# A change to a kernel

A Trainium2 kernel in raw Bass. Each change is traced through the code before it is run; then its result is given, and at the end why.

## The inputs

From the reference program:

~~~python
D_MODEL = 1024
BATCH = 1
SEQ = 256
DEPTH = 2
N_MIXERS = 2
N_HEADS = 8
HEAD_DIM = D_MODEL // N_HEADS
DIFF_HALF = HEAD_DIM // 2
MOBA_BLOCK = 256
MOBA_TOPK = 3
Q_BLOCK = 128
D_FF = -(-8 * D_MODEL // (3 * 256)) * 256
N_BUCKETS = 32
MAX_EXACT = N_BUCKETS // 2
MAX_DISTANCE = 2048
N_MOBA_LAYERS = (DEPTH + 1) // 2
N_DIFF_LAYERS = DEPTH // 2
RMS_EPS = 1e-6
NEG_INF = -1e30
DEPTH_2 = 1
N_MIXERS_2 = 3
CONF_CONV_WIDTH = 31
POOL_WINDOWS = (2, 4, 8, 16)
POOL_GROUPS = len(POOL_WINDOWS)
POOL_GROUP_DIM = D_MODEL // POOL_GROUPS
SHORT_CONV_WIDTH = 3
FFN_CONV_WIDTH = 3
D_FF_2 = 2816
LN_EPS = 1e-5
N_A = (DEPTH_2 + N_MIXERS_2 - 1) // N_MIXERS_2
N_B = (DEPTH_2 + N_MIXERS_2 - 2) // N_MIXERS_2
N_C = (DEPTH_2 + N_MIXERS_2 - 3) // N_MIXERS_2
_drawn_inputs = setup_inputs
def setup_inputs(seed=0):
    out = dict(first_inputs(seed))
    for name, value in second_inputs(seed + 1).items():
        if name != "x":
            out[name + "_2"] = value
    return out
def setup_inputs(seed=0):
    import zlib
    import numpy as np
    out = dict(_drawn_inputs(seed))
    spreads = {}
    factors = {'mod_b_2': 2.814,
     'norm_pre_mix_2': 5.671,
     'norm_post_mix_2': 6.04,
     'norm_pre_ffn_2': 4.676,
     'norm_post_ffn_2': 6.213,
     'a_pw1_b_2': 8.0,
     'a_dw_b_2': 7.641,
     'a_ln_g_2': 5.156,
     'a_ln_b_2': 8.0,
     'a_pw2_b_2': 8.0,
     'f_dw_b_2': 8.0}
    for name, (base, spread) in spreads.items():
        noise = np.random.default_rng([zlib.crc32(name.encode()), seed]).standard_normal(out[name].shape)
        drawn = base * np.exp(spread * noise) if base else spread * noise
        out[name] = __import__('jax').numpy.asarray(drawn.astype(out[name].dtype))
    for name, factor in factors.items():
        out[name] = (out[name] * factor).astype(out[name].dtype)
    return out
~~~

## The kernel

This version passes the check below. Parts that the changes do not touch are left out, as marked.

~~~python
from contextlib import ExitStack
import concourse.bass as bass
from concourse import mybir
F32 = mybir.dt.float32
F32R = mybir.dt.float32r
ALU = mybir.AluOpType
ACT = mybir.ActivationFunctionType
AX = mybir.AxisListType
P = 128
S = 256
D = 1024
H = 8
KT = D // P
TT = S // P
FT = 22
FF = FT * P
CONV = 31
NP = 13
EPS, LN_EPS = 1e-6, 1e-5
LAMBDA_INIT = 0.8 - 0.6 * 0.7408182206817179
REL = 384
BLK = 512
NBLK = 6 * D // BLK
PADW = S + CONV - 1
LAST = 5
# ... lines 26 to 29 left out
USE = {0: (0, 0, 0, 0), 1: (4, 4, 4, 4), 2: (15, 15, 15, 4), 3: (19, 19, 19, 8),
       4: (30, 30, 30, 8), 5: (34, 34, 32, 10)}
ROWS = {0: 0, 1: 8, 2: 30, 3: 38, 5: 60}
STEPS = {1: 0, 3: 22, 4: 44, 5: 52}
HEADS = {0: 0, 2: 8}
NI_A, NI_F, NI_C = H // 2, FT // 2, KT // 2
def build(nc, x, c, rel_bias, ada_w, ada_b, norm_g, moba_w_qkv, moba_w_o, diff_w_qkv, diff_w_o,
# ... lines 37 to 40 left out
    with ExitStack() as ctx:
        def sb(name, shape, dt=F32):
            return ctx.enter_context(nc.sbuf_tensor(name, shape, dt))
        def sem(name):
            return ctx.enter_context(nc.semaphore(name))
        rel_rows = nc.dram_tensor("rel_rows", (H, P, REL), F32, kind="Internal").ap()
# ... lines 47 to 50 left out
        acc = sb("acc", [P, 6 * D])
# ... lines 52 to 55 left out
        head_bias = sb("head_bias", [P, H, REL])
# ... lines 57 to 66 left out
        ident = sb("ident", [P, P])
        ones = sb("ones", [P, P])
# ... lines 69 to 71 left out
        work = ctx.enter_context(nc.psum_tensor("work", [P, 4, 512], F32))
# ... lines 73 to 97 left out
        onehot = mix[0:32, 6 * P:6 * P + REL]
        relrow = mix[0:H, 6 * P + REL:6 * P + 2 * REL]
# ... lines 100 to 103 left out
        mhalf, eps2 = small[:, 12:13], small[:, 13:14]
# ... lines 105 to 110 left out
        lneps, ln_ms, ln_rs = small[:, 48:49], small[:, 50:52], small[:, 52:54]
        ld = [sem(f"unit_loaded{u}") for u in range(8)]
        hi = [sem(f"unit_hi{u}") for u in range(8)]
        lo = [sem(f"unit_lo{u}") for u in range(8)]
# ... lines 115 to 121 stand in the diff
        lam_loaded, lam_seq, lam_exp = sem("lam_loaded"), sem("lam_seq"), sem("lam_exp")
        b2_loaded, gain_loaded = sem("b2_loaded"), sem("gain_loaded")
        id_zero, consts = sem("id_zero"), sem("consts")
        par_T, cols_ready, csil_ready = sem("par_T"), sem("cols_ready"), sem("csil_ready")
# ... lines 126 to 130 left out
        mod_cols, mod_cols_used = sem("mod_cols"), sem("mod_cols_used")
        mod_ga, mod_gf = sem("mod_ga"), sem("mod_gf")
        mod_ga_used, mod_gf_used = sem("mod_ga_used"), sem("mod_gf_used")
        gate_done, act_done = sem("gate_done"), sem("act_done")
# ... lines 135 to 139 left out
        p_done, pT_mm, pT_ev = sem("p_done"), sem("pT_mm"), sem("pT_ev")
# ... lines 141 to 156 left out
        def sweep(eng, peel, n, s, body):
            for i in range(peel):
                body(i, True)
            end = n - 1 if s == LAST else n
            if end - peel > 1:
                with eng.Fori(peel, end) as i:
                    body(i, True)
            elif end > peel:
                body(peel, True)
            if s == LAST:
                body(n - 1, False)
# ... lines 168 to 174 left out
        def _(sp):
            def load(u, n, src):
# ... lines 177 to 181 left out
                sp.dma_start(dst, src).then_inc(ld[u], 16)
# ... lines 183 to 186 left out
            def unit(s, p, i, j):
                at = i * (2 * P) + j * P
                if s in (0, 2):
                    src = col_unit(qkv_w[s][0], at + p * D) if p < 3 else row_unit(o_w[s][0], at)
                elif s == 4:
                    src = col_unit(a_pw1_w_2[0], at + p * D)
                else:
                    src = col_unit(in_w[s], at + p * FF) if p < 2 else row_unit(out_w[s], at)
# ... lines 195 to 198 left out
            def ada_quarters(layer, b, ks):
                m8 = (b + NBLK * layer) * 8
                for k in ks:
                    need(sp, gemv, m8 + (2 * k - 6))
                    sp.dma_start(ada_raw[:, k, :, :],
                                 ada[layer][k * 2 * P:(k + 1) * 2 * P, bass.ds(b * BLK, BLK)]
                                 .rearrange("(k p) n -> p k n", p=P)).then_inc(ada_ld[k], 16)
            def ada_block(layer, b):
                ada_quarters(layer, b, range(4))
# ... lines 208 to 210 left out
            ada_block(0, 0)
            for p in range(3):
                ada_block(0, p + 1)
                units(0, (p,), 0, 0)
                units(0, (p,), 0, 1)
            for s in range(LAST + 1):
                more = s < LAST
                if s in (0, 2):
                    def attention_loads(i, j):
                        if isinstance(i, int) and i == NI_A:
                            if more:
                                units(s + 1, (0, 1), 0, j)
                            unit(s, 3, i - 1, j)
                            if more:
                                unit(s + 1, 2, 0, j)
                        else:
# ... lines 227 to 235 stand in the diff
                    attention_loads(NI_A, 1)
                elif s == 4:
                    with sp.Fori(1, NI_C) as i:
# ... lines 239 to 245 left out
                    if more:
                        units(5, (2,), 0, 0)
# ... lines 248 to 264 stand in the diff
                    ffn_loads(NI_F, 1)
                    if more:
                        if s == 1:
                            units(2, (2,), 0, 0)
                            units(2, (2,), 0, 1)
# ... lines 270 to 299 stand in the diff
                        else (norm_post_mix_2[0], norm_post_ffn_2[0]))
                for g, src in zip((Ga, Gf), post):
                    pool.dma_start(g[:], row(src)).then_inc(gain_loaded, 16)
                if layer == 2:
                    pool.dma_start(b2row, a_pw2_b_2[0:1, :]).then_inc(b2_loaded, 16)
            def rstd(ss, ms, rs, ss_done, ms_done, rs_done, at, t):
                pool.wait_ge(ss_done, at + 1)
# ... lines 307 to 313 stand in the diff
                    rstd(ssx, msx, rsx, ssx_done, msx_done, rsx_done, 2 * s + t, t)
# ... lines 315 to 321 stand in the diff
                            t = at % TT
                            pool.wait_ge(oss, i * 4 + at + 1)
                            pool.tensor_tensor(mso[:, t:t + 1], sso[:, t:t + 1], eps2, ALU.add).then_inc(oms, 1)
                            pool.wait_ge(oms, i * 4 + at + 1)
                            pool.tensor_tensor(rso[:, t:t + 1], mso[:, t:t + 1], mhalf, ALU.pow)\
                                .then_inc(ors, 1)
                    with pool.Fori(0, NI_A) as i:
                        head_rstd(i)
                if s == 4:
                    pool.wait_ge(lms_done, 1)
# ... lines 332 to 337 stand in the diff
                pe.wait_ge(lo[u], n + 1)
                for k in range(KT):
# ... lines 340 to 342 left out
                    for m, (w, h) in enumerate(((whi, h_hi), (whi, h_lo), (wlo, h_hi))):
                        mm = pe.matmul(dst, w[:, u, ws], h[:, k, :], start=(k == 0 and m == 0),
                                       stop=(k == KT - 1 and m == 2))
# ... lines 346 to 348 left out
            def row_product(a_h, a_l, u, n, first=False, end=False):
                pe.wait_ge(lo[u], n + 1)
                for t in range(TT):
                    ts = slice(t * P, (t + 1) * P)
                    for m, (a, w) in enumerate(((a_h, whi), (a_h, wlo), (a_l, whi))):
                        for f in range(2):
                            mm = pe.matmul(Y[:, 2 * t + f, :], a[:, ts], w[:, u, f * 512:(f + 1) * 512],
                                           start=(first and m == 0), stop=(end and m == 2))
                    if t == 0 and end:
                        mm.then_inc(y0_done, 1)
                mm.then_inc(used[u], 1)
            def mod_columns(s, layer, b0):
                for b in range(b0, b0 + 2 * D // BLK):
                    pe.wait_ge(gemv, 8 * (NBLK * layer + b + 1))
                    for n in range(BLK // P):
                        m, at = (b - b0) * (BLK // P) + n, b * BLK + n * P
                        mm = pe.matmul(mod_bank[s][:, m:m + 1], acc[:, at:at + P], ones[:, 0:1], start=True, stop=True)
                mm.then_inc(mod_cols, 1)
            def mod_first(layer):
                mod_columns(2 * layer, layer, 0)
            def mod_gate(base, done):
                for f in range(2):
                    mm = pe.matmul(work[:, 2 + f, :], ones[:], acc[:, base + f * BLK:base + (f + 1) * BLK],
                                   start=True, stop=True)
                mm.then_inc(done, 1)
# ... lines 374 to 382 stand in the diff
                if s == 0:
                    pe.wait_ge(cols_ready, len(PAR_ROWS) - 1)
                else:
# ... lines 386 to 392 stand in the diff
                        at = (k % 2) * S + t * P
                        mm = pe.transpose(work[:, k // 2, at:at + P], xs[:, t, k * P:(k + 1) * P], ident[:])
                        if t == TT - 1 and k % 2:
                            mm.then_inc(hT, 1)
            pe.wait_ge(consts, 5)
            for g, rows in enumerate(PAR_ROWS):
                if g == 0:
                    pe.wait_ge(c_loaded, 32)
                elif g == 1:
                    pe.wait_ge(par_loaded, 16 * 16)
                pe.transpose(par_bank[g][:, 0:rows], prow[0:rows, g, :],
                             ident[0:rows, 0:rows]).then_inc(par_T, 1)
            pe.wait_ge(rel_loaded, 48)
            pe.matmul(Y[0:H, 0, 0:REL], relt[:], onehot, start=True, stop=True).then_inc(rel_mm, 1)
            def attention(s):
                hb, rb, nb, nb3 = HEADS[s], ROWS[s], USE[s][0], USE[s][3]
                def head_out_T(T, n):
                    pe.wait_ge(osn, (T - hb) * 2 + 2)
                    pe.wait_ge(v_ev, n)
                    for t in range(TT):
                        mm = pe.transpose(work[:, 1, S + t * P:S + (t + 1) * P], osc[:, t * P:(t + 1) * P], ident[:])
                    mm.then_inc(oT_mm, 1)
# ... lines 415 to 420 left out
                def head_values(i, j):
                    pe.wait_ge(pT_ev, i * 2 + (hb + j + 1))
# ... lines 423 to 464 left out
                def w_o(i, j, first=False, end=False):
                    pe.wait_ge(alo, i * 2 + (rb + j + 1))
                    row_product(a_hi[:, j, :], a_lo[:, j, :], 6 + j, i + nb3, first, end)
                def step(i, j):
# ... lines 469 to 481 left out
                    elif not start:
                        head_values(i - 1, 1)
                    if not start:
                        w_o(i - 1, j, first=isinstance(i, int) and i == 1 and j == 0)
# ... lines 486 to 490 left out
                with pe.Fori(2, NI_A) as i:
                    step(i, 0)
                    step(i, 1)
                T = hb + H
                if s == 2:
                    head_out_T(T - 2, T // 2)
                probs_T(T - 1, more=False)
                pe.wait_ge(sb_done, H if s == 0 else 2 * H + HEADS[2])
# ... lines 499 to 512 stand in the diff
                    pe.wait_ge(alo, i * 2 + (rb + j + 1))
                    row_product(a_hi[:, j, :], a_lo[:, j, :], 4 + j, i + nb2, first, end)
                def step(i, j):
                    start = isinstance(i, int) and i == 0
                    before = i * 2 + j - 1
                    if not start:
                        if s == 5:
                            pe.wait_ge(cv_g, before)
                        else:
                            pe.wait_ge(gate_done, before + fb)
                    col_product(work[:, 2 * j, 0:S], j, i + nb, s if start and j == 0 else None)
                    if not start:
                        if s == 5:
                            pe.wait_ge(cv_u, before)
                        else:
                            pe.wait_ge(act_done, before + fb)
                    col_product(work[:, 2 * j + 1, 0:S], 2 + j, i + nb)
                    if j == 1:
                        down(i, 0, first=start)
                    elif not start:
                        down(i - 1, 1)
                def both(i, more):
# ... lines 535 to 544 stand in the diff
                    T = i * 2 + j
                    pe.wait_ge(ulo, T + 1)
# ... lines 547 to 553 left out
                def mean_sum(t, first=False, end=False):
                    pe.wait_ge(conv_done, t + 1)
                    mm = pe.matmul(Y[:, 2, 0:S], ones[:], convT[:, bass.ds(t, 1), :].rearrange("p a n -> p (a n)"),
                                   start=first, stop=end)
                    if end:
                        mm.then_inc(mean_mm, 1)
                def step(i, j):
                    start = isinstance(i, int) and i == 0
                    before = i * 2 + (j - 1 + fb)
                    if not start:
                        pe.wait_ge(act_done, before)
# ... lines 565 to 574 left out
                def both(i, more):
                    step(i, 0)
                    step(i, 1)
                sweep(pe, 2, NI_C, 4, both)
                conv(NI_C - 1, 1)
                mean_sum(KT - 2)
                mean_sum(KT - 1, end=True)
                for h in range(2):
                    pe.wait_ge(sq_done, h + 1)
                    for t in range(TT):
                        for k in range(4):
                            at = k * S + t * P
                            mm = pe.matmul(Y[:, 2 * t + 1, 0:1], xs[:, h, at:at + P], ones[:, 0:1],
                                           start=(h == 0 and k == 0), stop=(h == 1 and k == 3))
                mm.then_inc(var_mm, 1)
                mod_gate_a(2)
                pe.wait_ge(ln_dg, TT)
# ... lines 592 to 598 stand in the diff
                    for f in range(2):
                        pe.matmul(Y[:, 2 * t + f, :], ones[0:1, :], b2row[:, f * 512:(f + 1) * 512],
                                  start=True, stop=False)
                for k in range(KT):
                    r, j = k // 2, k % 2
# ... lines 604 to 609 stand in the diff
                    pe.wait_ge(csil_ready, 1)
                    mod_first(0)
                if s:
                    pe.wait_ge(x_ready, 2 * s)
                else:
                    pe.wait_ge(rel_row, 1)
                if s in (0, 2):
                    attention(s)
                elif s == 4:
# ... lines 619 to 622 left out
        def _(act):
            def prep(u, n):
                act.wait_ge(ld[u], n * 16 + 16)
                need(act, used[u], n)
                act.activation(whi[:, u, :], raw[:, u, :], ACT.Copy).then_inc(hi[u], 1)
# ... lines 628 to 635 left out
            def params(dst, src, s):
                act.dma_start(dst, src).then_inc(s, 16)
# ... lines 638 to 644 left out
            act.activation(csil[:], par_bank[0][:, 0:16], ACT.Silu).then_inc(csil_ready, 1)
# ... lines 646 to 653 left out
            params(prow[0:2 * FT, 3, :], rows(f_dw_w_2[0, 2:3]), par_loaded)
            params(prow[2 * FT:4 * FT, 3, :], rows(f_dw_b_2), par_loaded)
            params(prow[0:16 * KT, 4, :], rows(a_dw_w_2[0, 0:16]), par_loaded)
            params(prow[0:15 * KT, 5, :], rows(a_dw_w_2[0, 16:CONV]), par_loaded)
            params(relt[:], rel_bias, rel_loaded)
            params(onehot, bucket_onehot, rel_loaded)
            params(relrow, causal_fill, rel_loaded)
            params(lam_in, bass.AP(diff_lambda.tensor, diff_lambda.offset, [[0, P], [1, 256]]), lam_loaded)
# ... lines 662 to 668 left out
            for t in range(TT):
                act.wait_ge(rsx_done, t + 1)
# ... lines 671 to 684 stand in the diff
                act.wait_ge(mod_cols_used, s + 1)
                def scaled(b):
                    act.wait_ge(hT, 4 * s + b + 1)
                    for k in (2 * b, 2 * b + 1):
                        bank = work[:, b, (k % 2) * S:(k % 2 + 1) * S]
                        a = act.activation(bank, bank, ACT.Identity, scale=colA[:, k:k + 1],
                                           bias=colB[:, k:k + 1])
# ... lines 692 to 711 left out
            def attention(s):
                hb, rb, nb, nb3 = HEADS[s], ROWS[s], USE[s][0], USE[s][3]
                ne = 2 if s == 0 else 4
                def probs_T(T):
                    act.wait_ge(pT_mm, T + 1)
                    need(act, pv_mm, T)
                    act.activation(pT, work[:, 0, 0:3 * P], ACT.Copy).then_inc(pT_ev, 1)
                def out_hi(i, j):
                    if s == 0:
                        act.wait_ge(pv_mm, i * 2 + (hb + j + 1))
                        src, by = work[:, 1, 0:S], 1.0
                    else:
                        act.wait_ge(oT_mm, i * 2 + (j + 1))
                        src, by = work[:, 1, S:2 * S], subg
                    need(act, used[6 + j], i + nb3)
                    act.activation(a_hi[:, j, :], src, ACT.Copy, scale=by).then_inc(ahi, 1)
# ... lines 728 to 767 left out
                def both(i, more):
# ... lines 769 to 782 left out
            def gated(s):
                rb, fb, nb, nb2 = ROWS[s], STEPS[s], USE[s][0], USE[s][2]
                gate = gate_of[s]
                def step(i, j, more):
# ... lines 787 to 791 left out
                    if not start:
                        act.wait_ge(act_done, F - 1)
                    if s == 5:
                        act.wait_ge(taps_ready, i * 2 + (3 * KT + j + 1))
                        act.activation(gate[:, j, :], work[:, 2 * j, 0:S], ACT.Identity, scale=taps[:, j, 4:5],
                                       bias=taps[:, j, 6:7]).then_inc(cv_g0, 1)
# ... lines 798 to 807 left out
                    act.wait_ge(act_done, F + 1)
                    need(act, used[4 + j], i + nb2)
                    act.activation(a_hi[:, j, :], act32[:, j, :], ACT.Copy).then_inc(ahi, 1)
                def both(i, more):
# ... lines 812 to 814 left out
            def conformer():
                nb, fb = USE[4][0], STEPS[4]
# ... lines 817 to 820 left out
                act.activation(tap_hi.bitcast(F32R), cols[:, ADW:ADW + CONV * KT]
                               .rearrange("p (c t) -> p t c", t=KT), ACT.Copy).then_inc(thi, 1)
                def step(i, j, more):
# ... lines 824 to 830 left out
                    if not start:
                        act.wait_ge(act_done, F - 1)
                    act.activation(gate[:, j, :], work[:, 2 * j + 1, 0:S], ACT.Sigmoid,
                                   bias=taps[:, j, 32:33]).then_inc(gate_done, 1)
                    if more:
                        prep(2 + j, i + (nb + 1))
                    act.wait_ge(act_done, F + 1)
# ... lines 838 to 846 left out
                def both(i, more):
# ... lines 848 to 851 left out
                act.activation(ln_mean, Y[:, 2, 0:S], ACT.Copy, scale=1.0 / D).then_inc(mean_done, 1)
# ... lines 853 to 856 left out
                act.wait_ge(diag_used, KT * NP)
                for j in range(2):
                    prep(6 + j, USE[4][3])
                act.wait_ge(var_mm, 1)
                act.activation(ln_ms, Y[:, 1::2, 0], ACT.Identity, scale=1.0 / D, bias=lneps).then_inc(lms_done, 1)
                for r in range(4):
                    act.wait_ge(z_done, r // 2 + 1)
                    for k in (2 * r, 2 * r + 1):
                        a = act.activation(convT[:, k, :], convT[:, k, :], ACT.Silu, scale=cols[:, LNG + k:LNG + k + 1],
                                           bias=cols[:, LNB + k:LNB + k + 1])
# ... lines 867 to 869 left out
                for p in (2, 3):
                    for j in range(2):
# ... lines 872 to 878 stand in the diff
                    attention(s)
                    post_norm(s, 7, USE[s][3] + NI_A - 1)
                elif s == 4:
                    conformer()
                    post_norm(s, 7, USE[4][3] + 1)
                else:
                    gated(s)
                    post_norm(s, 5, USE[s][2] + NI_F - 1)
        @block.vector
        def _(dve):
            def prep(u, n):
                dve.wait_ge(hi[u], n + 1)
                dve.tensor_tensor(wlo[:, u, :], raw[:, u, :], whi[:, u, :].bitcast(F32),
                                  ALU.subtract).then_inc(lo[u], 1)
            def gemv_step(layer, b, q):
                k, m = q // 2, b + NBLK * layer
                if q % 2 == 0:
                    dve.wait_ge(ada_ld[k], m * 16 + 16)
                if q:
                    dve.wait_ge(gemv, m * 8 + q)
                at = acc[:, bass.ds(b * BLK, BLK)]
# ... lines 900 to 909 stand in the diff
                dve.scalar_tensor_tensor(colA[:], mod_bank[s][:, KT:2 * KT], 1.0,
                                         cols[:, NORM + KT * s:NORM + KT * (s + 1)], ALU.add, ALU.mult)
                dve.tensor_copy(colB[:], mod_bank[s][:, 0:KT]).then_inc(mod_cols_used, 1)
            def pre_norm(s):
# ... lines 914 to 925 left out
                for b in range(4):
                    dve.wait_ge(hhi, 4 * s + b + 1)
                    hs = slice(2 * b, 2 * b + 2)
# ... lines 929 to 936 stand in the diff
                if b == 1:
                    dve.wait_ge(rel_mm, 1)
                    dve.tensor_tensor(relrow, Y[0:H, 0, 0:REL], relrow, ALU.add).then_inc(rel_row, 1)
# ... lines 940 to 954 stand in the diff
            def post_norm(s):
                G, G_used = (Ga, mod_ga_used) if s % 2 == 0 else (Gf, mod_gf_used)
# ... lines 957 to 967 left out
            def attention(s):
# ... lines 969 to 1024 left out
                def step(i, j, more):
                    T = i * 2 + (hb + j)
# ... lines 1027 to 1035 stand in the diff
                    def between():
                        if s == 2 and not first:
                            copy_out(T - 1)
                        if more:
                            prep(j, i + (nb + 1))
                            prep(2 + j, i + (nb + 1))
                    softmax(T, i * 2 + j, between)
                    if not first:
                        if s == 2:
                            norm_out(T - 1)
                        elif j:
# ... lines 1047 to 1049 left out
                    prep(6 + j, i + nb3)
                    sums(4, 8)
                    if more:
                        prep(4 + j, i + (nb + 1))
                def both(i, more):
                    step(i, 0, more)
                    step(i, 1, more)
                sweep(dve, 1, NI_A, s, both)
                T = hb + H
                if s == 2:
                    out_lo(NI_A - 1, 0)
                gate_a(s)
# ... lines 1062 to 1071 stand in the diff
                dve.tensor_tensor(lam_pr.rearrange("p (a n) -> p a n", a=2), lam[:, :, 0, :], lam[:, :, 1, :],
                                  ALU.mult).then_inc(lam_seq, 1)
# ... lines 1074 to 1081 left out
            def gated(s):
                rb, fb, nb, nb2 = ROWS[s], STEPS[s], USE[s][0], USE[s][2]
                gate = gate_of[s]
                fdw = cols[:, FDW:FDW + 8 * FT].rearrange("p (a g t) -> p a g t", a=4, g=2)
                def step(i, j, more):
                    start = isinstance(i, int) and i == 0
# ... lines 1088 to 1095 stand in the diff
                                          ALU.mult).then_inc(taps_ready, 1)
                    sums(0)
                    if not start:
                        prep(4 + j, i + nb2)
                    sums(1)
                    if s == 5:
                        g, u = work[:, 2 * j, :], work[:, 2 * j + 1, :]
                        gt, ut = gate[:, j, :], act32[:, j, :]
                        dve.wait_ge(taps_ready, t1 + 3 * KT)
# ... lines 1105 to 1107 left out
                        if more:
                            prep(j, i + (nb + 1))
# ... lines 1110 to 1122 left out
                        dve.wait_ge(cv_u, t1)
                        dve.wait_ge(gate_done, F + 1)
# ... lines 1125 to 1130 stand in the diff
                        sums(2)
                        dve.wait_ge(used[2 + j], i + (nb + 1))
                        dve.wait_ge(gate_done, F + 1)
                        dve.tensor_tensor(act32[:, j, :], work[:, 2 * j + 1, 0:S], gate[:, j, :],
                                          ALU.mult).then_inc(act_done, 1)
                        if more:
                            prep(2 + j, i + (nb + 1))
                        sums(3)
                    dve.wait_ge(ahi, i * 2 + (rb + j + 1))
                    dve.wait_ge(act_done, F + 1)
# ... lines 1141 to 1151 stand in the diff
                adw = cols[:, ADW:ADW + CONV * KT].rearrange("p (c t) -> p c t", t=KT)
                bias = cols[:, PW1B:PW1B + 3 * KT].rearrange("p (c t) -> p c t", t=KT)
# ... lines 1154 to 1158 left out
                def combine(i, j):
# ... lines 1160 to 1162 left out
                    dve.tensor_tensor(convT[:, bass.ds(T, 1), :].rearrange("p a n -> p (a n)"),
                                      Y[:, j, 0:S], part[:, j, :], ALU.add).then_inc(conv_done, 1)
                def step(i, j, more):
                    start = isinstance(i, int) and i == 0
                    T = i * 2 + j
                    F = T + fb
                    dve.tensor_scalar(taps[:, j, 0:CONV].rearrange("p (c t) -> p c t", t=1),
                                      adw[:, :, bass.ds(T, 1)], 1.0, None, ALU.mult).then_inc(taps_ready, 1)
                    dve.tensor_scalar(taps[:, j, CONV:CONV + 3].rearrange("p (c t) -> p c t", t=1),
                                      bias[:, :, bass.ds(T, 1)], 1.0, None, ALU.mult).then_inc(taps_ready, 1)
                    need(dve, diag_done, T * NP - NP)
                    dve.tensor_scalar(taps[:, j, 36:36 + 2 * NP].rearrange("p (t w c) -> p t w c", t=1, w=2),
                                      tap_parts[:, bass.ds(T, 1), :, :], 1.0, None, ALU.mult).then_inc(taps_ready, 1)
# ... lines 1176 to 1180 left out
                    dve.scalar_tensor_tensor(u[:, CONV - 1:PADW], work[:, 2 * j, 0:S], taps[:, j, 31:32],
                                             gate[:, j, :], ALU.add, ALU.mult).then_inc(act_done, 1)
                    if more:
                        prep(2 + j, i + (nb + 1))
                    dve.wait_ge(act_done, F + 1)
# ... lines 1186 to 1188 left out
                    for c, m in enumerate(range(NP, CONV)):
                        w = taps[:, j, m:m + 1]
                        sums = cacc[:, c % 2, :]
# ... lines 1192 to 1205 left out
                def both(i, more):
# ... lines 1207 to 1215 left out
                for j in range(2):
                    prep(6 + j, USE[4][3])
                gate_a(4)
                dve.wait_ge(lrs_done, 1)
                for t in range(TT):
                    d = dve.tensor_scalar(ln_diag[:, t, :], ident[:], ln_rs[:, t:t + 1], None, ALU.mult)
# ... lines 1222 to 1224 left out
                for h in range(2):
                    half = convT[:, 4 * h:4 * h + 4, :]
                    dve.tensor_tensor(half, half, work[:, 1, 0:S].unsqueeze(1).broadcast_to([P, 4, S]),
# ... lines 1228 to 1232 left out
                                      ALU.subtract).then_inc(p_lo, 1)
# ... lines 1234 to 1254 stand in the diff
                    post_norm(s)
                elif s == 4:
# ... lines 1257 to 1261 left out
def relative_constants():
# ... lines 1263 to 1265 left out
    rel = (S - 1) - np.arange(REL)
# ... lines 1267 to 1272 left out
    fill = np.broadcast_to(np.where(rel >= 0, 0.0, -1e30).astype(np.float32), (H, REL))
# ... lines 1274 to 1294 left out
~~~

## The check

Each version is built for the chip and then run in the instruction-level simulator with its race detector on. The run must end, and the outputs must be finite and agree with the reference within bounds. A version can fail by a data race, a semaphore race, a deadlock, NaN or inf, wrong values, a read of memory that it has not written, or a refusal by the build. The simulator fills memory that was never written with NaN and refuses most reads of bytes that still belong to an earlier tile. The race detector takes semaphore waits and drains, with what follows from them, as order. Queue order serves between TensorE's matmuls and transposes, except in the row-tile case below; on another engine it does not order a compute instruction's write after an earlier compute instruction's read, whatever the distance. It also counts as data races, when nothing orders them, two engines on one PSUM bank and 32-partition quadrant, reads included; two matmuls from different row tiles of one tiling mode into one bank and quadrant; and two Pool instructions in which different Q7 cores both read or both write the same 16 partitions, the cores being counted from each operand's start partition. A wait on an engine's compute instruction covers its earlier compute instructions. Most reads of SBUF or PSUM bytes last written under another tensor's name are refused, padding included.

## Change 1, to the kernel above

~~~diff
--- before.py
+++ after.py
@@ -115,7 +115,7 @@
         used = [sem(f"unit_multiplied{u}") for u in range(8)]
         ada_ld = [sem(f"ada_loaded{k}") for k in range(4)]
         gemv = sem("gemv_steps")
-        acc_zero, acc_bias = sem("acc_zero"), sem("acc_bias")
+        acc_zero, acc_bias = sem("acc_zero"), [sem(f"acc_bias{n}") for n in range(1, 7)]
         c_loaded, par_loaded, x_loaded = sem("c_loaded"), sem("par_loaded"), sem("x_loaded")
         rel_loaded, rel_mm, rel_row = sem("rel_loaded"), sem("rel_mm"), sem("rel_row")
         rel_stored, bias_loaded = sem("rel_stored"), sem("bias_loaded")
@@ -227,9 +227,11 @@
                             units(s, (0, 1), i, j)
                             unit(s, 3, i - 1, j)
                             unit(s, 2, i, j)
-                        if s == 0:
-                            ada_block(0, i * 2 + (j + 2))
-                    with sp.Fori(1, NI_A) as i:
+                        if s == 0 and not (isinstance(i, int) and i == 1):
+                            ada_block(0, i * 2 + j)
+                    attention_loads(1, 0)
+                    attention_loads(1, 1)
+                    with sp.Fori(2, NI_A) as i:
                         attention_loads(i, 0)
                         attention_loads(i, 1)
                     attention_loads(NI_A, 0)
@@ -248,17 +250,20 @@
                         units(5, (2,), 0, 1)
                 else:
                     def ffn_loads(i, j):
-                        if s < 5:
-                            ada_quarters(s // 2 + 1, i - 1, (2 * j, 2 * j + 1))
+                        if isinstance(i, int) and i <= 2:
+                            ada_quarters(s // 2, NBLK - 3 + i, (2 * j, 2 * j + 1))
+                        elif s < 5:
+                            ada_quarters(s // 2 + 1, i - 3, (2 * j, 2 * j + 1))
                         if not (isinstance(i, int) and i == 1):
                             unit(s, 2, i - 1, j)
                         if not (isinstance(i, int) and i == NI_F):
                             units(s, (0, 1), i, j)
                         elif more:
                             units(s + 1, (0, 1), 0, j)
-                    ffn_loads(1, 0)
-                    ffn_loads(1, 1)
-                    with sp.Fori(2, NI_F) as i:
+                    for i in (1, 2):
+                        ffn_loads(i, 0)
+                        ffn_loads(i, 1)
+                    with sp.Fori(3, NI_F) as i:
                         ffn_loads(i, 0)
                         ffn_loads(i, 1)
                     ffn_loads(NI_F, 0)
@@ -270,30 +275,20 @@
                         else:
                             pw2_pair(0, 2, USE[4][2])
                             pw2_pair(1, 3, USE[4][3])
-                        ada_block(s // 2 + 1, NBLK - 1)
+                        ada_block(s // 2 + 1, NBLK - 3)
             for t in range(TT):
                 sp.wait_ge(x_ready, 2 * LAST + t + 1)
                 sp.dma_start(out[0, t * P:(t + 1) * P, :], xt[:, t, :]).then_inc(stored, 16)
             sp.wait_ge(stored, 16 * TT)
         @block.gpsimd
         def _(pool):
-            pool.memset(ident[:], 0.0).then_inc(id_zero, 1)
-            pool.wait_ge(id_zero, 1)
-            pool.affine_select(out=ident[:], in_=ident[:], compare_op=ALU.not_equal, fill=1.0, base=0,
-                               pattern=[[-1, P]], channel_multiplier=1).then_inc(consts, 1)
-            pool.memset(ones[:], 1.0).then_inc(consts, 1)
-            pool.memset(mhalf, -0.5).then_inc(consts, 1)
-            pool.memset(eps2, 2 * EPS).then_inc(consts, 1)
-            pool.memset(lneps, LN_EPS).then_inc(consts, 1)
             def row(src):
                 return bass.AP(src.tensor, src.offset, [[0, P], [1, D]])
-            def acc_init(layer):
-                if layer:
-                    pool.wait_ge(mod_gf, layer)
-                    pool.memset(acc[:], 0.0).then_inc(acc_zero, 1)
-                pool.wait_ge(acc_zero, layer + 1)
-                bias = ada_b[layer:layer + 1, :] if layer < 2 else mod_b_2[0:1, :]
-                pool.dma_start(acc[0:1, :], bias).then_inc(acc_bias, 16)
+            def acc_init(n, layer, lo_c, hi_c):
+                pool.memset(acc[:, lo_c:hi_c], 0.0).then_inc(acc_zero, 1)
+                pool.wait_ge(acc_zero, n)
+                bias = ada_b[layer:layer + 1, lo_c:hi_c] if layer < 2 else mod_b_2[0:1, lo_c:hi_c]
+                pool.dma_start(acc[0:1, lo_c:hi_c], bias).then_inc(acc_bias[n - 1], 16)
             def gains(layer):
                 need(pool, x_ready, 4 * layer)
                 post = ((norm_g[layer, 1], norm_g[layer, 3]) if layer < 2
@@ -307,7 +302,16 @@
                 pool.tensor_scalar(ms[:, t:t + 1], ss[:, t:t + 1], EPS, None, ALU.add).then_inc(ms_done, 1)
                 pool.wait_ge(ms_done, at + 1)
                 pool.tensor_tensor(rs[:, t:t + 1], ms[:, t:t + 1], mhalf, ALU.pow).then_inc(rs_done, 1)
-            acc_init(0)
+            acc_init(1, 0, 0, 2 * D)
+            pool.memset(ident[:], 0.0).then_inc(id_zero, 1)
+            pool.wait_ge(id_zero, 1)
+            pool.affine_select(out=ident[:], in_=ident[:], compare_op=ALU.not_equal, fill=1.0, base=0,
+                               pattern=[[-1, P]], channel_multiplier=1).then_inc(consts, 1)
+            pool.memset(ones[:], 1.0).then_inc(consts, 1)
+            pool.memset(mhalf, -0.5).then_inc(consts, 1)
+            pool.memset(eps2, 2 * EPS).then_inc(consts, 1)
+            pool.memset(lneps, LN_EPS).then_inc(consts, 1)
+            acc_init(2, 0, 2 * D, 6 * D)
             pool.wait_ge(consts, 5)
             for s in range(LAST + 1):
                 for t in range(TT):
@@ -315,7 +319,17 @@
                 if s % 2 == 0:
                     gains(s // 2)
                 elif s < 5:
-                    acc_init(s // 2 + 1)
+                    pool.wait_ge(mod_ga, s // 2 + 1)
+                    pool.wait_ge(mod_cols, s + 1)
+                    acc_init(s + 2, s // 2 + 1, 0, 5 * D)
+                if s == 0:
+                    pool.wait_ge(rel_row, 1)
+                    pool.dma_start(rel_rows, relrow.unsqueeze(1).broadcast_to([H, P, REL])).then_inc(rel_stored, 16)
+                    pool.wait_ge(rel_stored, 16)
+                    for off, lo_c, hi_c in ((255, 0, P), (127, P, 3 * P)):
+                        src = bass.AP(rel_rows.tensor, rel_rows.offset + off,
+                                      [[REL - 1, P], [P * REL, H], [1, hi_c - lo_c]])
+                        pool.dma_start(head_bias[:, :, lo_c:hi_c], src).then_inc(bias_loaded, 16)
                 if s == 2:
                     def head_rstd(i):
                         for at in range(2 * TT):
@@ -332,6 +346,9 @@
                     pool.tensor_tensor(ln_rs, ln_ms, mhalf.broadcast_to([P, TT]), ALU.pow).then_inc(lrs_done, 1)
                 for t in range(TT):
                     rstd(ssy, msy, rsy, ssy_done, msy_done, rsy_done, 2 * s + t, t)
+                if s in (1, 3):
+                    pool.wait_ge(mod_gf, s // 2 + 1)
+                    acc_init(s + 3, s // 2 + 1, 5 * D, 6 * D)
         @block.tensor
         def _(pe):
             def col_product(dst, u, n, early=None, before=None):
@@ -374,9 +391,9 @@
             def mod_gate_a(layer):
                 pe.wait_ge(gemv, 8 * (NBLK * layer + 6))
                 mod_gate(2 * D, mod_ga)
-            def mod_rest(layer):
+            def mod_next(layer):
                 mod_columns(2 * layer + 1, layer, 3 * D // BLK)
-                pe.wait_ge(mod_ga_used, layer + 1)
+            def mod_gate_f(layer):
                 pe.wait_ge(gemv, 8 * NBLK * (layer + 1))
                 mod_gate(5 * D, mod_gf)
             def pre_norm(s):
@@ -386,7 +403,6 @@
                     pe.wait_ge(mod_cols_used, s + 1)
                 if s % 2:
                     pe.wait_ge(mod_ga_used, s // 2 + 1)
-                    pe.wait_ge(mod_gf_used, s // 2 + 1)
                 for t in range(TT):
                     pe.wait_ge(xs_ready, 2 * s + t + 1)
                     for k in range(KT):
@@ -499,14 +515,14 @@
                 mod_gate_a(s // 2)
                 head_values(NI_A - 1, 1)
                 w_o(NI_A - 1, 0)
+                if s == 2:
+                    pe.wait_ge(pT_ev, T)
+                    mod_next(1)
+                    head_out_T(T - 1, T // 2)
+                w_o(NI_A - 1, 1, end=True)
                 if s == 0:
                     pe.wait_ge(pT_ev, T)
-                    mod_rest(s // 2)
-                else:
-                    pe.wait_ge(pT_ev, T)
-                    mod_rest(s // 2)
-                    head_out_T(T - 1, T // 2)
-                w_o(NI_A - 1, 1, end=True)
+                    mod_next(0)
             def gated(s):
                 rb, fb, nb, nb2 = ROWS[s], STEPS[s], USE[s][0], USE[s][2]
                 def down(i, j, first=False, end=False):
@@ -535,10 +551,11 @@
                     step(i, 0)
                     step(i, 1)
                 sweep(pe, 1, NI_F, s, both)
+                pe.wait_ge(act_done, fb + FT)
+                mod_gate_f(s // 2)
+                down(NI_F - 1, 1, end=True)
                 if s < LAST:
-                    pe.wait_ge(act_done, fb + FT - 1)
                     mod_first(s // 2 + 1)
-                down(NI_F - 1, 1, end=True)
             def conformer():
                 nb, fb = USE[4][0], STEPS[4]
                 def conv(i, j):
@@ -592,7 +609,6 @@
                 for t in range(TT):
                     mm = pe.matmul(work[:, 1, t * P:(t + 1) * P], ones[:], ln_diag[:, t, :], start=True, stop=True)
                 mm.then_inc(lrs_mm, 1)
-                mod_rest(2)
                 pe.wait_ge(b2_loaded, 16)
                 pe.wait_ge(lms_done, 1)
                 for t in range(TT):
@@ -604,6 +620,7 @@
                     pe.wait_ge(p_lo, r + 1)
                     row_product(h_hi[:, k, :], h_lo[:, k, :], 4 + 2 * (r % 2) + j,
                                 USE[4][2 + r % 2] + r // 2, end=(k == KT - 1))
+                mod_next(2)
             for s in range(LAST + 1):
                 pre_norm(s)
                 if s == 0:
@@ -671,14 +688,6 @@
                 act.activation(xs[:, t, :], xt[:, t, :], ACT.Copy, scale=rsx[:, t:t + 1]).then_inc(xs_ready, 1)
             for u in range(4):
                 prep(u, 0)
-            act.wait_ge(rel_row, 1)
-            act.dma_start(rel_rows, relrow.unsqueeze(1).broadcast_to([H, P, REL])).then_inc(rel_stored, 16)
-            for u in range(4, 6):
-                prep(u, 0)
-            act.wait_ge(rel_stored, 16)
-            for off, lo_c, hi_c in ((255, 0, P), (127, P, 3 * P)):
-                src = bass.AP(rel_rows.tensor, rel_rows.offset + off, [[REL - 1, P], [P * REL, H], [1, hi_c - lo_c]])
-                act.dma_start(head_bias[:, :, lo_c:hi_c], src).then_inc(bias_loaded, 16)
             def pre_norm(s):
                 if s:
                     pre_stats(s)
@@ -872,7 +881,7 @@
                         prep(2 * p + j, USE[4][p] + 1)
             for s in range(LAST + 1):
                 pre_norm(s)
-                if s in (2, 4, 5):
+                if s in (0, 2, 4, 5):
                     for j in range(2):
                         prep(4 + j, USE[s][2])
                 if s in (0, 2):
@@ -900,10 +909,8 @@
                 ccol = (8 if layer == 2 else 0) + q
                 dve.scalar_tensor_tensor(at, ada_raw[:, k, q % 2, :], csil[:, ccol:ccol + 1], at,
                                          ALU.mult, ALU.add).then_inc(gemv, 1)
-            def gemv_start(layer):
-                dve.wait_ge(acc_bias, 16 * (layer + 1))
-                if layer == 0:
-                    dve.wait_ge(csil_ready, 1)
+            def gemv_start(n):
+                dve.wait_ge(acc_bias[n - 1], 16)
             def columns(s):
                 dve.wait_ge(mod_cols, s + 1)
                 dve.wait_ge(cols_ready, len(PAR_ROWS) - 1)
@@ -929,8 +936,8 @@
                     dve.tensor_tensor(h_lo[:, hs, :].rearrange("p k n -> p (k n)"), work[:, b, :],
                                       h_hi[:, hs, :].rearrange("p k n -> p (k n)").bitcast(F32),
                                       ALU.subtract).then_inc(hlo, 1)
-            dve.memset(acc[:], 0.0).then_inc(acc_zero, 1)
-            gemv_start(0)
+            gemv_start(1)
+            dve.wait_ge(csil_ready, 1)
             for b in range(4):
                 for q in range(KT):
                     gemv_step(0, b, q)
@@ -940,15 +947,12 @@
                 if b > 1:
                     prep(2 * b - 4, 0)
                     prep(2 * b - 3, 0)
-            prep(4, 0)
-            prep(5, 0)
             def gate_a(s):
                 dve.wait_ge(mod_ga, s // 2 + 1)
                 dve.wait_ge(gain_loaded, 32 * (s // 2 + 1))
                 dve.tensor_tensor(Ga[:], work[:, 2:4, :].rearrange("p a b -> p (a b)"), Ga[:],
                                   ALU.mult).then_inc(mod_ga_used, 1)
             def gate_f(s):
-                columns(s + 1)
                 dve.wait_ge(mod_gf, s // 2 + 1)
                 dve.tensor_tensor(Gf[:], work[:, 2:4, :].rearrange("p a b -> p (a b)"), Gf[:],
                                   ALU.mult).then_inc(mod_gf_used, 1)
@@ -1027,9 +1031,12 @@
                     start = isinstance(i, int) and i == 0
                     first = start and j == 0
                     def sums(q0, q1):
-                        if s == 0:
+                        if s == 0 and not start:
                             for q in range(q0, q1):
-                                gemv_step(0, i * 2 + (4 + j), q)
+                                gemv_step(0, i * 2 + (2 + j), q)
+                        elif s == 2 and start and j:
+                            for q in range(q0, q1):
+                                gemv_step(1, NBLK - 3, q)
                     sums(0, 4)
                     if s == 2 and not start:
                         out_lo(i - 1, j)
@@ -1062,10 +1069,7 @@
                 if s == 2:
                     copy_out(T - 1)
                     norm_out(T - 1)
-                    gate_f(s)
                 out_lo(NI_A - 1, 1)
-                if s == 0:
-                    gate_f(s)
             def lam_and_gain():
                 dve.wait_ge(lam_loaded, 16)
                 lam = lam_in.rearrange("p (a b n) -> p a b n", a=2, b=2)
@@ -1088,8 +1092,10 @@
                     t1 = i * 2 + (j + 1)
                     F = i * 2 + (fb + j)
                     def sums(q):
-                        if s < 5:
-                            gemv_step(s // 2 + 1, i, 4 * j + q)
+                        if isinstance(i, int) and i < 2:
+                            gemv_step(s // 2, NBLK - 2 + i, 4 * j + q)
+                        elif s < 5:
+                            gemv_step(s // 2 + 1, i - 2, 4 * j + q)
                     if s == 5:
                         dve.tensor_scalar(taps[:, j, 0:8].rearrange("p (a g t) -> p a g t", a=4, g=2),
                                           fdw[:, :, :, bass.ds(i * 2 + j, 1)], 1.0, None,
@@ -1125,6 +1131,8 @@
                         dve.tensor_tensor(ut, ut, gt, ALU.mult).then_inc(act_done, 1)
                         if more:
                             prep(2 + j, i + (nb + 1))
+                        sums(2)
+                        sums(3)
                     else:
                         if more:
                             prep(j, i + (nb + 1))
@@ -1141,11 +1149,13 @@
                     dve.tensor_tensor(a_lo[:, j, :], act32[:, j, :], a_hi[:, j, :].bitcast(F32),
                                       ALU.subtract).then_inc(alo, 1)
                 def both(i, more):
+                    if isinstance(i, int) and i == 1 and s < 5:
+                        gemv_start(s + 2)
                     step(i, 0, more)
                     step(i, 1, more)
-                if s < 5:
-                    gemv_start(s // 2 + 1)
-                sweep(dve, 1, NI_F, s, both)
+                gemv_start(s + 1)
+                sweep(dve, 2, NI_F, s, both)
+                gate_f(s)
             def conformer():
                 nb, fb = USE[4][0], STEPS[4]
                 gate = gate_of[4]
@@ -1234,21 +1244,18 @@
                 for p in (2, 3):
                     for j in range(2):
                         prep(2 * p + j, USE[4][p] + 1)
-                gate_f(4)
-            columns(0)
+                for q in range(KT):
+                    gemv_step(2, NBLK - 3, q)
             for s in range(LAST + 1):
-                if s and s % 2 == 0:
-                    columns(s)
+                columns(s)
                 pre_norm(s)
-                if s in (2, 4, 5):
+                if s in (0, 2, 4, 5):
                     for j in range(2):
                         prep(4 + j, USE[s][2])
-                if s in (2, 4):
-                    for q in range(KT):
-                        gemv_step(s // 2, NBLK - 1, q)
                 if s in (0, 2):
                     if s == 0:
                         dve.wait_ge(bias_loaded, 32)
+                        gemv_start(2)
                     else:
                         lam_and_gain()
                     attention(s)
~~~

### Trace

1. The hunks, in order.
 - `acc_bias` becomes six semaphores, indexed `n - 1`.
 - SP attention: trip 1 is peeled and carries no ada block. Later trips load block `i * 2 + j`.
 - SP ffn: trips 1 and 2 load blocks 10 and 11 of the current layer, later trips load block `i - 3` of the next layer, and the tail loads block `NBLK - 3`.
 - Pool: `acc_init(n, layer, lo_c, hi_c)` zeroes column ranges of `acc`; the constants move between inits 1 and 2. Pool also takes over the `rel_rows` store and the `head_bias` loads, and gains an init at the end of s = 1 and 3.
 - PE: `mod_rest` splits into `mod_next` and `mod_gate_f`. The `mod_gf_used` wait goes. `mod_gate_f` and `mod_first` move to the end of `gated`, `mod_next` to the end of `attention(0)` and of the conformer.
 - ACT: the rel DMAs and the early prep of units 4 and 5 go; that prep now follows `pre_norm(0)`.
 - DVE: the `acc` memset goes, the gemv blocks are rescheduled, `gate_f` moves after the FFN sweep, and `columns(s)` runs for every s.

2. Block coverage on DVE, with NBLK = 12. Layer 0 has blocks 0..3 at the start, then `i * 2 + (2 + j)` for i = 1..3, giving 4..9, then `NBLK - 2 + i` in s = 1, giving 10 and 11. Layer 1 has `i - 2` for i = 2..10, giving 0..8, then block 9 at s = 2 step (0,1), then 10 and 11 in s = 3. Layer 2 has 0..8 in s = 3, block 9 at the conformer's end, and 10 and 11 in s = 5. Each block occurs once, in order. In s = 5 the new `sums(2)` and `sums(3)` supply q = 2, 3 and 6, 7.

3. SP order against that. Initial loads cover 0..3. `attention_loads(2, j)` loads 4 and 5, trip 3 loads 6 and 7, and trip `NI_A` = 4 loads 8 and 9. FFN trips 1 and 2 load 10 and 11; trips 3..11 load 0..8; the tail loads 9. The sequence matches DVE. For layer 1 block 9, m = 21, DVE waits `ada_ld` ≥ 21·16 + 16 = 352, which is 22 loads.

4. Can the later attention loads form a cycle? DVE step (1,0) needs block 4, which SP issues after the unit loads of `attention_loads(2, 0)`. Those reuse units 0, 2, 6 and 4, whose previous contents DVE splits in step (0,0). Block 5 needs `gemv` progress from block 4 in step (1,0), and the step (1,0) units precede it on SP. Trip 4 repeats this with block 8 for step (3,0). In s = 5, SP waits on block 9's `gemv` at the conformer's end, and the s = 4 loads precede that wait. The full wait inside `load` is left out, but the printed split order leaves no cycle.

5. `acc` lifetimes. Init 1 covers 0..2D, blocks 0..3; `gemv_start(1)` waits for it. Init 2 covers the rest and `gemv_start(2)` precedes attention 0. Init 3 clears 0..5D after `mod_ga` ≥ 1 and `mod_cols` ≥ 2. PE increments `mod_cols` for `mod_first(0)`, then `mod_next(0)`, whose columns run over blocks 6..9, that is 3D..5D. All three readers below 5D are thus done. DVE's blocks 10 and 11 lie in 5D..6D, disjoint from the memset.

6. Does layer 1 accumulate before its zero? `gemv_start(s + 2)` at i = 1 waits `acc_bias[2]` before block 0 at i = 2; the peel of 2 makes i = 1 a Python integer. Init 4 follows `mod_gf` ≥ 1 and clears 5D..6D; `gated(3)` begins with `gemv_start(4)`. Inits 5 and 6 repeat this with `mod_cols` ≥ 4 and `mod_gf` ≥ 2. Every bias semaphore gets exactly one DMA's 16, and `acc_zero` reaches n before each bias DMA.

7. PSUM banks of the moved gate. `mod_gate_f` writes `work` banks 2 and 3, which step j = 1 used. `pe.wait_ge(act_done, fb + FT)` waits for all 22 products, the last of which waited on the gate and reads bank 3 itself. `gate_f` reads the banks after `mod_gf`. `mod_first` follows on PE while that read may run: could its bank be 2 or 3? The `mod_bank` definition is left out. Before the change it ran after `act_done` of `fb + FT - 1`, beside step (10,1), whose banks 2 and 3 were still live. A passing placement there is outside those two banks, and outside Y, which was accumulating.

8. Removal of the `mod_gf_used` wait. At s = 2 and 4 PE rewrites banks 2 and 3 only after `mod_cols_used` ≥ s + 1; that increment comes from `columns(s)`, later in DVE order than `gate_f`, so it covers the read. At s = 1, 3, 5 the remaining `mod_ga_used` wait covers `gate_a`.

9. `mod_next`. At s = 0 and 2 it follows `pT_ev` ≥ T. Its bank is not 2 or 3, since the old code wrote those right after. In s = 2 `head_out_T` writes bank 1 after it; the old order already let DVE's `columns` read run beside that transpose. Its `gemv` wait for block 9 is met: s = 0 step (3,1), s = 2 step (0,1), and for the conformer the DVE steps at its end, none of which waits on `mod_next`. `columns(s + 1)` then follows `post_norm(s)`, before PE's transposes.

10. Start-up. Pool waits only on its own zeroing before the constants, so PE, then ACT's `csil_ready`, then DVE proceed. Pool's `rel_row` wait at s = 0 is met by DVE at b = 1, after `rel_mm`. The rstd for x and `gains(0)` come first and depend on loads only. Units 4 and 5 are prepared by both ACT and DVE with `USE[0][2]` = 0, and the attention preps then start at 1, so the counts agree.

11. The rel DMAs on Pool: the source is SBUF and the targets DRAM and SBUF, legal for that queue; nothing is cast. `rel_stored` ≥ 16 orders the DRAM read back, and DVE waits `bias_loaded` ≥ 32. What goes from ACT is its wait on `rel_stored`, and `relrow` is part of `mix`. Could ACT overwrite those columns while the store reads them? ACT's early attention writes and the rest of `mix` are left out. `pT` writes follow `pT_mm`, downstream of DVE's softmax and hence of `bias_loaded`. No printed ACT write reaches `relrow` early, though this is not fully closed.

12. Forecast: the counts, the zero ranges and the banks all line up. The riskiest new access is the memset of `acc[:, 0:5D]` next to live blocks 10 and 11, closed by `pool.wait_ge(mod_cols, s + 1)` and the 5D split. The residual doubt is a data race on `mix` from step 11. A pass is expected.

Verdict before the run: it passes the check (chance of passing: 77 in 100).

### Result

The version passed the check.

## Why change 1 passed

A near version failed with a semaphore race:

~~~text
SemaphoreRace: DVE (I-5836) waits for semaphore $138 acc_bias >= 16, which can be met by Pool (I-967) (incremented it to 16) and also by Pool (I-979) (incremented it to 32): on hardware the wait may pass after either.
~~~

From that version to this one:

~~~diff
--- before.py
+++ after.py
@@ -116,5 +116,5 @@
         ada_ld = [sem(f"ada_loaded{k}") for k in range(4)]
         gemv = sem("gemv_steps")
-        acc_zero, acc_bias = sem("acc_zero"), sem("acc_bias")
+        acc_zero, acc_bias = sem("acc_zero"), [sem(f"acc_bias{n}") for n in range(1, 7)]
         c_loaded, par_loaded, x_loaded = sem("c_loaded"), sem("par_loaded"), sem("x_loaded")
         rel_loaded, rel_mm, rel_row = sem("rel_loaded"), sem("rel_mm"), sem("rel_row")
@@ -289,5 +289,5 @@
                 pool.wait_ge(acc_zero, n)
                 bias = ada_b[layer:layer + 1, lo_c:hi_c] if layer < 2 else mod_b_2[0:1, lo_c:hi_c]
-                pool.dma_start(acc[0:1, lo_c:hi_c], bias).then_inc(acc_bias, 16)
+                pool.dma_start(acc[0:1, lo_c:hi_c], bias).then_inc(acc_bias[n - 1], 16)
             def gains(layer):
                 need(pool, x_ready, 4 * layer)
@@ -911,5 +911,5 @@
                                          ALU.mult, ALU.add).then_inc(gemv, 1)
             def gemv_start(n):
-                dve.wait_ge(acc_bias, 16 * n)
+                dve.wait_ge(acc_bias[n - 1], 16)
             def columns(s):
                 dve.wait_ge(mod_cols, s + 1)
@@ -1132,4 +1132,6 @@
                         if more:
                             prep(2 + j, i + (nb + 1))
+                        sums(2)
+                        sums(3)
                     else:
                         if more:
~~~

The easiest place to break is the bias semaphore. `acc_init(1, 0, 0, 2 * D)` and `acc_init(2, 0, 2 * D, 6 * D)` issue two DMAs on Pool, and no wait on the first DMA stands between them. DVE's first wait, `gemv_start(1)`, does not hold Pool back.

In the near version both incremented one `acc_bias`, and `dve.wait_ge(acc_bias, 16 * n)` with n = 1 could be met at 16 or at 32, as the message says. Its two Pool instructions are likely these two DMAs. That rule comes from the message. The Trainium skill's DMA page agrees: two DMAs in flight on one semaphore can fill a count before the first has landed, so each slot needs its own. On a chip DVE could then add to row 0 of `acc` before the bias overwrites it.

Here `.then_inc(acc_bias[n - 1], 16)` and `dve.wait_ge(acc_bias[n - 1], 16)` give each init its own semaphore, so only one DMA can meet each wait. The kernel before the change shared one safely: its later inits waited on `mod_gf`, which follows DVE's earlier bias wait.

Inits 4 and 5 likely had the same exposure, since Pool's waits before init 5 (`rstd` for s = 3, then `mod_ga` and `mod_cols` from attention 2) are all met before `gemv_start(4)`, which follows `pre_norm(3)` on DVE (not run).

The trace in hindsight. Step 6 decided it: "Every bias semaphore gets exactly one DMA's 16" is the near version's missing property, though the trace did not name the unordered pair and ranked the `acc` memset as riskier. Step 2 closed the s = 5 gap through `sums(2)` and `sums(3)`.

Step 7 is false for s = 5: "reads bank 3 itself" holds for s = 1 and 3, while at s = 5 the product is `dve.tensor_tensor(ut, ut, gt, ALU.mult)` on `act32` and `gate`.
Step 10 is false in "depend on loads only": `rstd` also waits for a computed sum, `pool.wait_ge(ss_done, at + 1)`.
Step 11 is false in "the source is SBUF" for the `head_bias` loads, which read `rel_rows` in DRAM; it holds for the `rel_rows` store alone.

Steps 4, 7, 9 and 11 leaned on left-out lines or inference. The pass settles, in the simulator, the `mix` doubt and the unseen `mod_bank` placement.

To carry over. When one DMA fill is split into several that share a semaphore, check that each wait's count can be met only by its own DMA, or that the next DMA is issued only after that wait has passed or after the DMAs it counts have completed.
